# A change to a kernel

A Trainium2 kernel in raw Bass for eight cores. Each change is traced through the code before it is run; then its result is given, and at the end why.

## The reference

~~~python
import math
import jax, jax.numpy as jnp
from jax import lax
import numpy as np
D_MODEL = 1024
BATCH = 16
SEQ = 2048
DEPTH = 4
CHUNK = 64
D_MIX = D_MODEL
LRU_HEADS = 8
LRU_WIDTH = D_MIX // 2
LRU_HEAD_DIM = LRU_WIDTH // LRU_HEADS
SC_GROUPS = 8
SC_WIDTH = D_MIX - LRU_WIDTH
SC_GROUP_DIM = SC_WIDTH // SC_GROUPS
LRU_CONV = 4
SC_CONV = 3
MLP_CONV = 3
D_FF = 3 * D_MODEL
LRU_C = 8.0
IN_COLS = 2 * LRU_WIDTH + 3 * SC_WIDTH
EPS = 1e-6
kernel_name = "hybrid_rglru_shortconv_convffn_trunk"
def rms_norm(x, g):
    xf = x.astype(jnp.float32)
    y = xf * lax.rsqrt(jnp.mean(xf * xf, axis=-1, keepdims=True) + EPS)
    return (y * g.astype(jnp.float32)).astype(x.dtype)
def causal_dwconv(x, w, b=None):
    k_width = w.shape[0]
    s = x.shape[1]
    xp = jnp.pad(x, ((0, 0), (k_width - 1, 0), (0, 0)))
    y = xp[:, 0:s] * w[0]
    for k in range(1, k_width):
        y = y + xp[:, k:k + s] * w[k]
    if b is not None:
        y = y + b
    return y
def block_diag_linear(x, w, b):
    bsz, s, _ = x.shape
    h, dh, _ = w.shape
    xh = x.reshape(bsz, s, h, dh)
    y = jnp.einsum('bshd,hde->bshe', xh, w) + b
    return y.reshape(bsz, s, h * dh)
def linear_scan(a, b):
    def combine(left, right):
        a_l, b_l = left
        a_r, b_r = right
        return a_l * a_r, a_r * b_l + b_r
    _, h = lax.associative_scan(combine, (a, b), axis=1)
    return h
def rg_lru(x, w_a, b_a, w_x, b_x, lam):
    xf = x.astype(jnp.float32)
    r = jax.nn.sigmoid(block_diag_linear(xf, w_a.astype(jnp.float32), b_a.astype(jnp.float32)))
    i = jax.nn.sigmoid(block_diag_linear(xf, w_x.astype(jnp.float32), b_x.astype(jnp.float32)))
    log_a = -LRU_C * r * jax.nn.softplus(-lam.astype(jnp.float32))
    a = jnp.exp(log_a)
    mult = jnp.sqrt(jnp.clip(-jnp.expm1(2.0 * log_a), 0.0, None))
    h = linear_scan(a, mult * (i * xf))
    return h.astype(x.dtype)
def setup_inputs(seed: int = 0) -> dict:
    key = jax.random.key(seed)
    ks = jax.random.split(key, 24)
    f32 = jnp.float32
    def nrm(k, shape, fan_in):
        return jax.random.normal(k, shape, f32) * (fan_in ** -0.5)
    def gain(k, shape):
        return 1.0 + 0.05 * jax.random.normal(k, shape, f32)
    def bias(k, shape):
        return 0.01 * jax.random.normal(k, shape, f32)
    u = jax.random.uniform(ks[7], (DEPTH, LRU_WIDTH), f32, 0.9, 0.999)
    s = u ** (1.0 / LRU_C)
    lam = jnp.log(s) - jnp.log1p(-s)
    return {
        "x": jax.random.normal(ks[0], (BATCH, SEQ, D_MODEL), f32),
        "norm1_g": gain(ks[1], (DEPTH, D_MODEL)),
        "w_in": nrm(ks[2], (DEPTH, D_MODEL, IN_COLS), D_MODEL),
        "lru_conv_w": nrm(ks[3], (DEPTH, LRU_CONV, LRU_WIDTH), LRU_CONV),
        "lru_conv_b": bias(ks[4], (DEPTH, LRU_WIDTH)),
        "lru_w_a": nrm(ks[5], (DEPTH, LRU_HEADS, LRU_HEAD_DIM, LRU_HEAD_DIM), LRU_HEAD_DIM),
        "lru_b_a": bias(ks[6], (DEPTH, LRU_HEADS, LRU_HEAD_DIM)),
        "lru_w_x": nrm(ks[8], (DEPTH, LRU_HEADS, LRU_HEAD_DIM, LRU_HEAD_DIM), LRU_HEAD_DIM),
        "lru_b_x": bias(ks[9], (DEPTH, LRU_HEADS, LRU_HEAD_DIM)),
        "lru_lambda": lam,
        "sc_conv_w": nrm(ks[10], (DEPTH, SC_CONV, SC_WIDTH), SC_CONV),
        "lru_out_g": gain(ks[11], (DEPTH, LRU_WIDTH)),
        "sc_out_g": gain(ks[12], (DEPTH, SC_WIDTH)),
        "w_out": nrm(ks[13], (DEPTH, D_MIX, D_MODEL), D_MIX),
        "norm2_g": gain(ks[14], (DEPTH, D_MODEL)),
        "mlp_w_up": nrm(ks[15], (DEPTH, D_MODEL, D_FF), D_MODEL),
        "mlp_w_gate": nrm(ks[16], (DEPTH, D_MODEL, D_FF), D_MODEL),
        "mlp_conv_w": nrm(ks[17], (DEPTH, MLP_CONV, D_FF), MLP_CONV),
        "mlp_conv_b": bias(ks[18], (DEPTH, D_FF)),
        "mlp_w_down": nrm(ks[19], (DEPTH, D_FF, D_MODEL), D_FF),
        "final_g": gain(ks[20], (D_MODEL,)),
    }
def reference(x, norm1_g, w_in, lru_conv_w, lru_conv_b, lru_w_a, lru_b_a, lru_w_x, lru_b_x,
              lru_lambda, sc_conv_w, lru_out_g, sc_out_g, w_out, norm2_g, mlp_w_up, mlp_w_gate,
              mlp_conv_w, mlp_conv_b, mlp_w_down, final_g):
    h = x
    for l in range(DEPTH):
        u = rms_norm(h, norm1_g[l])
        proj = jnp.einsum('bsd,dc->bsc', u, w_in[l])
        o = 0
        lru_x = proj[..., o:o + LRU_WIDTH]; o += LRU_WIDTH
        lru_gate = proj[..., o:o + LRU_WIDTH]; o += LRU_WIDTH
        sc_b = proj[..., o:o + SC_WIDTH]; o += SC_WIDTH
        sc_c = proj[..., o:o + SC_WIDTH]; o += SC_WIDTH
        sc_v = proj[..., o:o + SC_WIDTH]
        xa = causal_dwconv(lru_x, lru_conv_w[l], lru_conv_b[l])
        ya = rg_lru(xa, lru_w_a[l], lru_b_a[l], lru_w_x[l], lru_b_x[l], lru_lambda[l])
        ya = ya * jax.nn.gelu(lru_gate, approximate=True)
        yb = sc_b * causal_dwconv(sc_c * sc_v, sc_conv_w[l])
        y = jnp.concatenate([rms_norm(ya, lru_out_g[l]), rms_norm(yb, sc_out_g[l])], axis=-1)
        h = h + jnp.einsum('bsc,cd->bsd', y, w_out[l])
        v = rms_norm(h, norm2_g[l])
        up = jnp.einsum('bsd,df->bsf', v, mlp_w_up[l])
        gate = jnp.einsum('bsd,df->bsf', v, mlp_w_gate[l])
        act = jax.nn.gelu(causal_dwconv(up, mlp_conv_w[l], mlp_conv_b[l]), approximate=True) * gate
        h = h + jnp.einsum('bsf,fd->bsd', act, mlp_w_down[l])
    return rms_norm(h, final_g)
~~~

## The kernel

This version passes the check below. Parts that the changes do not touch are left out, as marked.

~~~python
import numpy as np
from contextlib import ExitStack
import concourse.bass as bass
import concourse.mybir as mybir
from concourse.bass_utils import run_bass_kernel_spmd
F32 = mybir.dt.float32
BF16 = mybir.dt.bfloat16
AF = mybir.ActivationFunctionType
ALU = mybir.AluOpType
D = 1024
S = 2048
L = 4
NCORES = 8
SPC = 2
N = 512
NTS = S // N
KC = D // 128
NF = 24
EPS = 1e-6
SLOT = 1024
PIECE = 4 * SLOT
NPA = 7
NPM = 18
P_G1, P_CW, P_CB, P_BA, P_BX, P_LAM, P_SW, P_GA, P_GB, P_G2, P_MW, P_MB, P_FG = (
    0, 8, 24, 28, 32, 36, 40, 52, 56, 60, 68, 140, 164)
P_MD, P_M1, P_LD, P_L1, P_L2, P_SD, P_S1, NPV = 172, 220, 244, 256, 264, 268, 276, 280
SET_G = "gelu_apprx_tanh_and_others"
SET_E = "natural_log_exp_and_others"
class Eng:
    def __init__(self, name, h, sem, is_dma=False):
        self.name, self.h, self.sem, self.is_dma = name, h, sem, is_dma
        self.count = 0
        self.known = {}
        self.snaps = {}
class Buf:
    __slots__ = ("name", "w", "r", "ap")
    def __init__(self, name, ap=None):
        self.name = name
        self.ap = ap
        self.w = None
        self.r = {}
class Sched:
    def _deps(self, reads, writes):
        deps = {}
        def add(e, t):
            if e.is_dma:
                t = e.count
            if t > deps.get(e, 0):
                deps[e] = t
        for b in reads:
            if b.w is not None:
                add(*b.w)
        for b in writes:
            if b.w is not None:
                add(*b.w)
            for e, t in b.r.items():
                add(e, t)
        return deps
    def _wait(self, eng, deps):
        order = sorted(deps.items(), key=lambda it: it[0].is_dma)
        for e, t in order:
            if e is eng and eng.name == "pe":
                continue
            if t > eng.known.get(e, 0):
                eng.h.wait_ge(e.sem, t)
                self._learn(eng, e, t)
    def _learn(self, eng, e, t):
        known = eng.known
        if t > known.get(e, 0):
            known[e] = t
        for x, u in e.snaps.get(t, {}).items():
            if u > known.get(x, 0):
                known[x] = u
    def _mark(self, eng, tk, reads, writes):
        for b in reads:
            if tk > b.r.get(eng, 0):
                b.r[eng] = tk
        for b in writes:
            b.w = (eng, tk)
            b.r = {}
    def op(self, eng, reads, writes, fn):
        self._wait(eng, self._deps(reads, writes))
        ins = fn()
        eng.count += 1
        ins.then_inc(eng.sem, 1)
        eng.snaps[eng.count] = {x: u for x, u in eng.known.items() if x is not eng}
        self._mark(eng, eng.count, reads, writes)
    def dma(self, q, chan, reads, writes, fn):
        self._wait(q, self._deps(reads, writes))
        ins = fn()
        chan.count += 16
        ins.then_inc(chan.sem, 16)
        chan.snaps[chan.count] = {x: u for x, u in q.known.items() if x is not chan}
        self._mark(chan, chan.count, reads, writes)
class Pool:
    def __init__(self, name, bufs):
        self.name, self.bufs = name, bufs
        self.at = [0.0] * len(bufs)
        self.free = [True] * len(bufs)
    def best(self):
        i = None
        for k, f in enumerate(self.free):
            if f and (i is None or self.at[k] < self.at[i]):
                i = k
        return i
class Val:
    __slots__ = ("pool", "slot", "buf", "last_w", "since", "left", "end")
    def __init__(self, pool=None, buf=None):
        self.pool, self.buf = pool, buf
        self.slot = None
        self.last_w = None
        self.since = []
        self.left = 0
        self.end = 0.0
    @property
    def ap(self):
        return self.buf.ap
class Task:
    __slots__ = ("eng", "occ", "lat", "uses", "outs", "fn", "aset", "lane", "seq", "npred", "succ", "ready",
                 "start", "xfer", "tail")
class Graph:
    def __init__(self):
        self.tasks = []
    def add(self, eng, cost, uses, outs, fn, aset=None, lane=0, xfer=0.0, after=(), behind=None):
        t = Task()
        t.eng, (t.occ, t.lat) = eng, cost
        t.uses, t.outs, t.fn, t.aset, t.lane = uses, outs, fn, aset, lane
        t.seq = len(self.tasks)
        t.succ, t.npred, t.ready, t.xfer, t.tail = [], 0, 0.0, xfer, []
        if behind is not None:
            behind.tail.append(t)
            t.npred += 1
        preds = {}
        for v in uses:
            if v.last_w is not None:
                preds[v.last_w.seq] = v.last_w
        for v in outs:
            if v.last_w is not None:
                preds[v.last_w.seq] = v.last_w
            for r in v.since:
                preds[r.seq] = r
        for p in after:
            preds[p.seq] = p
        preds.pop(t.seq, None)
        for p in preds.values():
            p.succ.append(t)
            t.npred += 1
        for v in uses:
            v.since.append(t)
        for v in outs:
            v.last_w = t
            v.since = []
        for v in set(uses) | set(outs):
            v.left += 1
        self.tasks.append(t)
        return t
TABLE = 1.3
HOLD = 6.0
MARGIN = {0: 0.4, 1: 0.25}
def arrange(graph):
    engines = ("pe", "act", "dve", "pool", "sp")
    ready = {e: [] for e in engines}
    free = {e: 0.0 for e in engines}
# ... lines 164 to 170 left out
    def begin(t):
        at = t.ready
        if t.eng == "pe":
            at += MARGIN[t.lane]
        for v in t.outs:
            if v.pool is not None and v.slot is None:
                i = v.pool.best()
                if i is None:
                    return None
                if v.pool.at[i] > at:
                    at = v.pool.at[i]
        return at
# ... lines 183 to 207 left out
    while left:
# ... lines 209 to 247 left out
        for s in t.succ:
# ... lines 249 to 252 left out
            if s.npred == 0:
                ready[s.eng].append(s)
                touched.add(s.eng)
        for s in t.tail:
            if at > s.ready:
                s.ready = at
            s.npred -= 1
            if s.npred == 0:
                ready[s.eng].append(s)
                touched.add(s.eng)
        for x in touched:
            picks[x] = choose(x)
    graph.span = max(free.values())
    graph.busy = busy
    return order
C_MM = 0.2165
A_PS, A_PSB, A_PSS, A_SB, A_SBB, A_TINY = (0.50, 0.68), (0.59, 0.77), (0.68, 0.86), (0.54, 0.72), (0.71, 0.89), (0.18, 0.34)
G_TT = (1.2, 1.4)
FIRST = "dve"
HOW = ("dve", "dve", "dve")
V_TT, V_ST, V_SCAN, V_TINY = (0.61, 0.78), (0.67, 0.84), (1.20, 1.38), (0.11, 0.26)
def build_nc():
    nc = bass.Bass("TRN2", target_bir_lowering=False)
    es = ExitStack()
    def dram(name, shape, dt=F32, kind="ExternalInput"):
        return nc.dram_tensor(name, shape, dt, kind=kind).ap()
    xT = dram("xT", [SPC, D, S])
    pvec = dram("pvec", [128, L, NPV])
    bdw = dram("bdw", [128, L * 1024])
    w_a = dram("w_a", [L, NPA, 128, PIECE])
    w_m = dram("w_m", [L, NPM, 128, PIECE])
    yT = dram("yT", [SPC, D, S], kind="ExternalOutput")
    ca = dram("ca", [L, NPA, 128, PIECE], BF16, "Internal")
    cm = dram("cm", [L, NPM, 128, PIECE], BF16, "Internal")
    def sb(name, shape, dt=F32):
        return es.enter_context(nc.sbuf_tensor(name, shape, dt))
    def sem(name):
        return es.enter_context(nc.semaphore(name))
    eng = {
        "pe": Eng("pe", nc.tensor, sem("s_pe")),
        "act": Eng("act", nc.scalar, sem("s_act")),
        "dve": Eng("dve", nc.vector, sem("s_dve")),
        "pool": Eng("pool", nc.gpsimd, sem("s_pool")),
        "sp": Eng("sp", nc.sync, sem("s_sp")),
    }
    sc = Sched()
    def chan(name):
        return Eng(name, None, sem("c_" + name), is_dma=True)
    NTA, NTM, NRM, NRA = 13, 4, 5, 3
    h_sb = [sb(f"h{s}", [128, KC, N]) for s in range(SPC)]
    v_sb = [sb(f"v{s}", [128, KC, N], BF16) for s in range(SPC)]
    act_sb = sb("actb", [128, NF, N], BF16)
    yy_sb = sb("yy", [128, KC, N], BF16)
# ... lines 306 to 327 left out
    ps_t = [es.enter_context(nc.psum_tensor(f"ps{i}", [128, N], F32)) for i in range(8)]
    def pool(name, tiles):
        return Pool(name, [Buf(f"{name}{i}", t) for i, t in enumerate(tiles)])
# ... lines 331 to 333 left out
    p_rm, p_ra = pool("rm", rm_sb), pool("ra", ra_sb)
    def fixed(name):
        return Val(buf=Buf(name))
    hv = [[fixed(f"h{s}_{k}") for k in range(KC)] for s in range(SPC)]
    vv = [[fixed(f"v{s}_{k}") for k in range(KC)] for s in range(SPC)]
    av = [fixed(f"a{f}") for f in range(NF)]
    yv = [fixed(f"y{k}") for k in range(KC)]
    v_tlu = [[fixed(f"tlu{s}_{f}") for f in range(NF)] for s in range(SPC)]
    v_tll = [[fixed(f"tll{s}_{j}") for j in range(4)] for s in range(SPC)]
    v_tlc = [[fixed(f"tlc{s}_{j}") for j in range(4)] for s in range(SPC)]
    v_cru = [[fixed(f"cru{s}_{l}") for l in range(L)] for s in range(SPC)]
    v_crl = [[fixed(f"crl{s}_{l}") for l in range(L)] for s in range(SPC)]
    v_crc = [[fixed(f"crc{s}_{l}") for l in range(L)] for s in range(SPC)]
    v_sth = [[[fixed(f"sth{s}_{l}_{j}") for j in range(4)] for l in range(L)] for s in range(SPC)]
    v_scr, v_pv, v_der, v_tmp, v_cst, v_ones = (fixed(n) for n in
                                               ("scr", "pv", "der", "tmp", "cst", "ones"))
    v_bd = [fixed(f"bd{l}") for l in range(L)]
    v_ca = [[fixed(f"ca{l}_{p}") for p in range(NPA)] for l in range(L)]
    v_cm = [[fixed(f"cm{l}_{p}") for p in range(NPM)] for l in range(L)]
    c_pv, c_bd = chan("pv"), [chan(f"bd{l}") for l in range(L)]
    c_x = [[chan(f"x{s}_{k}") for k in range(KC)] for s in range(SPC)]
    c_rm, c_sm = [chan(f"rm{i}") for i in range(NRM)], [chan(f"sm{i}") for i in range(NRM)]
    c_rf = [chan(f"rf{i}") for i in range(NRM)]
    c_ru = [chan(f"ru{i}") for i in range(NRA)]
    c_ra, c_sa = [chan(f"ra{i}") for i in range(NRA)], [chan(f"sa{i}") for i in range(NRA)]
    c_out = [chan(f"out{i}") for i in range(NTA)]
    g = Graph()
    def bufs(vals):
        return [v.buf for v in vals]
    def op(e, cost, reads, writes, fn, aset=None, lane=0):
        def go():
            sc.op(eng[e], bufs(reads), bufs(writes), fn)
        return g.add(e, cost, reads, writes, go, aset, lane)
    def mm(n, reads, bank, pairs, lane, start=True, stop=True, after=()):
        def go():
            pe = eng["pe"]
            sc._wait(pe, sc._deps(bufs(reads), [bank.buf]))
            ins = None
            for i, (lhsT, rhs) in enumerate(pairs()):
                ins = nc.tensor.matmul(bank.ap[:, :], lhsT, rhs, start=(start and i == 0),
                                       stop=(stop and i == n - 1))
            pe.count += 1
            ins.then_inc(pe.sem, 1)
            pe.snaps[pe.count] = {x: u for x, u in pe.known.items() if x is not pe}
            sc._mark(pe, pe.count, bufs(reads), [bank.buf])
        occ = n * C_MM
        g.add("pe", (occ, occ + 0.25), reads, [bank], go, None, lane, 0.0, after)
    def dma(q, ch, reads, writes, fn, xfer, lane=0, behind=None):
        def go():
            sc.dma(eng[q], ch(), bufs(reads), bufs(writes), fn)
        return g.add(q, (0.55, 0.6) if q == "pool" else (0.08, 0.1), reads, writes, go, None, lane, xfer, (), behind)
    def pcol(l, c):
        return pv_sb[:, l, c:c + 1]
    def dcol(l, i, j):
        return der_sb[:, l, i, j:j + 1]
    vec, sca, ten = nc.vector, nc.scalar, nc.tensor
    def stt(reads, writes, out, in0, scalar, in1, op0=ALU.mult, op1=ALU.add, lane=0, cost=V_ST):
        op("dve", cost, reads, writes, lambda: vec.scalar_tensor_tensor(
            out=out(), in0=in0(), scalar=scalar, in1=in1(), op0=op0, op1=op1), None, lane)
    def tt(reads, writes, out, in0, in1, alu, lane=0, cost=V_TT):
        return op("dve", cost, reads, writes, lambda: vec.tensor_tensor(out=out(), in0=in0(), in1=in1(), op=alu), None, lane)
    def act(reads, writes, out, in_, func, cost, aset=None, lane=0, bias=None, scale=None):
        kw = {}
        if bias is not None:
            kw["bias"] = bias
        if scale is not None:
            kw["scale"] = scale
        op("act", cost, reads, writes, lambda: sca.activation(out=out(), in_=in_(), func=func, **kw), aset, lane)
    dma("sp", lambda: c_pv, [], [v_pv], lambda: nc.sync.dma_start(out=pv_sb[:, :, :], in_=pvec), 1.0)
    def load_x(s, t, held=()):
        for k in range(KC):
            dma("sp", lambda k=k: c_x[s][k], list(held), [hv[s][k]], lambda k=k: nc.sync.dma_start(
                out=h_sb[s][:, k, :], in_=xT[s, k * 128:(k + 1) * 128, t * N:(t + 1) * N]), 0.9)
# ... lines 407 to 411 left out
    lam = pv_sb[:, :, P_LAM:P_LAM + 4]
    op("act", A_TINY, [v_pv], [v_tmp], lambda: sca.activation(
        out=tmp_sb[:, :, :], in_=lam, func=AF.Exp, scale=-1.0), SET_E)
    op("act", A_TINY, [v_tmp, v_cst], [v_tmp], lambda: sca.activation(
        out=tmp_sb[:, :, :], in_=tmp_sb[:, :, :], func=AF.Ln, bias=cst_sb[:, 1:2], scale=1.0), SET_E)
    for idx, col in ((0, P_BA), (1, P_BX)):
        op("dve", V_TINY, [v_pv], [v_der], lambda idx=idx, col=col: vec.tensor_scalar(
            out=der_sb[:, :, idx, :], in0=pv_sb[:, :, col:col + 4], scalar1=0.5, scalar2=None, op0=ALU.mult))
    for idx, mul in ((2, 4.0), (3, -4.0)):
        op("dve", V_TINY, [v_tmp], [v_der], lambda idx=idx, mul=mul: vec.tensor_scalar(
            out=der_sb[:, :, idx, :], in0=tmp_sb[:, :, :], scalar1=mul, scalar2=None, op0=ALU.mult))
    def halves(ap):
        return ap.rearrange("p (a b) -> p a b", b=2048)
    def load_bd(l, held):
        dma("pool", lambda: c_bd[l], held, [v_bd[l]], lambda: nc.gpsimd.dma_start(
            out=bd_sb[:, l, :, :, :].rearrange("p g j c -> p (g j c)"), in_=bdw[:, l * 1024:(l + 1) * 1024]), 1.8)
    last = {}
    def ring(first, l, count, pl, src, cache, vc, cl, cs, lane, cf):
        out = []
        for p in range(count):
            if first:
                early = lane == 0 and l == 0
                pool_, land, keep = (p_rm, c_rf, c_sm) if early and p >= NRA else (pl, cf, cs)
                v = Val(pool=pool_)
                behind = last.get("first" if l == 0 else pl)
                held = [hv[0][5]] if early and p == 0 else []
                d = dma("pool", lambda v=v, land=land: land[v.slot], held, [v], lambda v=v, p=p: nc.gpsimd.dma_start(
                    out=halves(v.ap[:, :]), in_=halves(src[l, p])), 6.2, lane, behind)
                last[pl] = last["first"] = d
                if lane == 0 and p == 0:
                    load_bd(l, [])
                if early and p == NRA:
                    load_x(1, 0, [v])
                dma("sp", lambda v=v, keep=keep: keep[v.slot], [v], [vc[l][p]], lambda v=v, p=p: nc.sync.dma_start(
                    out=cache[l, p], in_=v.ap[:, :]), 3.2, lane)
            else:
                v = Val(pool=pl)
                behind = last.get(pl)
                last[pl] = dma("sp", lambda v=v: cl[v.slot], [vc[l][p]], [v], lambda v=v, p=p: nc.sync.dma_start(
                    out=v.ap[:, :], in_=cache[l, p]), 3.2, lane, behind)
            out.append(v)
        return out
    def wslot(pieces, i, c):
        v = pieces[i // 4]
        o = (i % 4) * SLOT + c * 128
        return v.ap[:, o:o + 128]
    def stats(srcs, scale, lane=0, how="pool"):
        n = len(srcs)
        e, cost_add = ((nc.gpsimd, G_TT) if how == "pool" else (nc.vector, V_TT))
        acc = Val(pool=p_ac) if how != "pe" else None
        bank = Val(pool=p_ps) if how == "pe" else None
        prev = None
        for i, (sv, ap, cost) in enumerate(srcs):
            q = Val(pool=p_sq)
            act([sv], [q], lambda q=q: q.ap[:, :], lambda ap=ap: ap, AF.Square, cost, None, lane)
            if how == "pe":
                mm(1, [v_ones, q], bank, lambda q=q: [(ones_sb[:, :], q.ap[:, :])], lane, i == 0, i == n - 1)
                continue
            if i == 0:
                prev = q
                continue
            out = acc if i < n - 1 else Val(pool=p_sq)
            op(how, cost_add, [prev, q], [out], lambda a=prev, b=q, o=out: e.tensor_tensor(
                out=o.ap[:, :], in0=a.ap[:, :], in1=b.ap[:, :], op=ALU.add), None, lane)
            prev = out
        if how != "pe":
            bank = Val(pool=p_ps)
            mm(1, [v_ones, prev], bank, lambda: [(ones_sb[:, :], prev.ap[:, :])], lane)
        rs = Val(pool=p_ta)
        act([bank, v_cst], [rs], lambda: rs.ap[:, :], lambda: bank.ap[:, :], AF.Ln, A_PSB, SET_E, lane,
            bias=cst_sb[:, 0:1], scale=scale)
        act([rs], [rs], lambda: rs.ap[:, :], lambda: rs.ap[:, :], AF.Exp, A_SB, SET_E, lane, scale=-0.5)
        return rs
    def norm_h(s, l, gcol, how):
        rs = stats([(hv[s][k], h_sb[s][:, k, :], A_SB) for k in range(KC)], 1.0 / D, how=how)
        for k in range(KC):
            stt([hv[s][k], rs, v_pv], [vv[s][k]], lambda k=k: v_sb[s][:, k, :], lambda k=k: h_sb[s][:, k, :],
                pcol(l, gcol + k), lambda: rs.ap[:, :], ALU.mult, ALU.mult)
    done = []
    def phase_a(s, t, l):
        first = s == 0 and t == 0
        w = ring(first, l, NPA, p_ra, w_a, ca, v_ca, c_ra, c_sa, 0, c_ru)
        norm_h(s, l, P_G1, ("pe" if l == 0 else HOW[0]) if t == 0 else HOW[0])
        def proj(j, blk):
            bank = Val(pool=p_ps)
            i = j * 5 + blk
            mm(KC, [w[i // 4]] + vv[s], bank,
                lambda: [(wslot(w, i, k), v_sb[s][:, k, :]) for k in range(KC)], 0, after=window)
            return bank
        for j in range(4):
            window = done[-2] if len(done) > 1 else ()
            bl = proj(j, 0)
            x = Val(pool=p_ta)
            if t < NTS - 1:
                act([bl], [v_tll[s][j]], lambda j=j: tl_lx[s][:, j, :], lambda bl=bl: bl.ap[:, N - 3:N], AF.Copy, A_TINY)
            act([bl, v_pv], [x], lambda x=x: x.ap[:, :], lambda bl=bl: bl.ap[:, :], AF.Identity, A_PSS,
                bias=pcol(l, P_CB + j), scale=pcol(l, P_CW + j * 4 + 3))
            for k in (2, 1, 0):
# ... lines 510 to 573 left out
        if t < NTS - 1:
            def small(reads, writes, out, in0, in1, alu):
                tt(reads, writes, lambda: out, lambda: in0, lambda: in1, alu, cost=V_TINY)
            tl, cr = tl_lx[s], cr_lx[s][:, l, :, :]
            small(v_tll[s] + [v_pv], [v_crl[s][l]], cr, tl[:, :, :],
                  pv_sb[:, l, P_LD:P_LD + 12].rearrange("p (j c) -> p j c", c=3), ALU.mult)
            s8 = scr[:, 0:8].rearrange("p (j c) -> p j c", c=2)
            small(v_tll[s] + [v_pv], [v_scr], s8, tl[:, :, 1:3],
                  pv_sb[:, l, P_L1:P_L1 + 8].rearrange("p (j c) -> p j c", c=2), ALU.mult)
            small([v_scr], [v_crl[s][l]], cr[:, :, 0:2], cr[:, :, 0:2], s8, ALU.add)
            s4 = scr[:, 8:12].rearrange("p (j c) -> p j c", c=1)
            small(v_tll[s] + [v_pv], [v_scr], s4, tl[:, :, 2:3],
                  pv_sb[:, l, P_L2:P_L2 + 4].rearrange("p (j c) -> p j c", c=1), ALU.mult)
            small([v_scr], [v_crl[s][l]], cr[:, :, 0:1], cr[:, :, 0:1], s4, ALU.add)
            tl, cr = tl_cv[s], cr_cv[s][:, l, :, :]
            small(v_tlc[s] + [v_pv], [v_crc[s][l]], cr, tl[:, :, :],
                  pv_sb[:, l, P_SD:P_SD + 8].rearrange("p (j c) -> p j c", c=2), ALU.mult)
            small(v_tlc[s] + [v_pv], [v_scr], s4, tl[:, :, 1:2],
                  pv_sb[:, l, P_S1:P_S1 + 4].rearrange("p (j c) -> p j c", c=1), ALU.mult)
            small([v_scr], [v_crc[s][l]], cr[:, :, 0:1], cr[:, :, 0:1], s4, ALU.add)
        for grp, gcol in ((1, P_GB), (0, P_GA)):
            rs = stats([(yv[grp * 4 + j], yy_sb[:, grp * 4 + j, :], A_SB) for j in range(4)], 1.0 / 512, how=FIRST if first else HOW[1])
            for j in range(4):
                k = grp * 4 + j
                stt([yv[k], rs, v_pv], [yv[k]], lambda k=k: yy_sb[:, k, :], lambda k=k: yy_sb[:, k, :],
                    pcol(l, gcol + j), lambda rs=rs: rs.ap[:, :], ALU.mult, ALU.mult)
        for oc in range(KC):
            bank = Val(pool=p_ps)
            i = 20 + oc
            mm(KC, [w[i // 4]] + yv, bank, lambda i=i: [(wslot(w, i, k), yy_sb[:, k, :]) for k in range(KC)], 0)
            tt([bank, hv[s][oc]], [hv[s][oc]], lambda oc=oc: h_sb[s][:, oc, :], lambda oc=oc: h_sb[s][:, oc, :],
               lambda bank=bank: bank.ap[:, :], ALU.add)
        norm_h(s, l, P_G2, FIRST if first else HOW[2])
    def phase_m(s, t, l):
        first = s == 0 and t == 0
        w = ring(first, l, NPM, p_rm, w_m, cm, v_cm, c_rm, c_sm, 1, c_rf)
        gates = {}
        def up(f, which):
            bank = Val(pool=p_ps)
            i = 2 * f + which
            mm(KC, [w[i // 4]] + vv[s], bank,
                lambda: [(wslot(w, i, k), v_sb[s][:, k, :]) for k in range(KC)], 1)
            return bank
        def pre(f):
            b = up(f, 0)
            a = Val(pool=p_tm)
            if t < NTS - 1:
                act([b], [v_tlu[s][f]], lambda: tl_up[s][:, f, :], lambda: b.ap[:, N - 2:N], AF.Copy, A_TINY, lane=1)
            act([b, v_pv], [a], lambda: a.ap[:, :], lambda: b.ap[:, :], AF.Identity, A_PSS, lane=1,
                bias=pcol(l, P_MB + f), scale=pcol(l, P_MW + f * 3 + 2))
            for k in (1, 0):
                o = 2 - k
                stt([b, a, v_pv], [a], lambda o=o: a.ap[:, o:N], lambda o=o: b.ap[:, 0:N - o],
                    pcol(l, P_MW + f * 3 + k), lambda o=o: a.ap[:, o:N], lane=1)
            if t > 0:
                tt([a, v_cru[s][l]], [a], lambda: a.ap[:, 0:2], lambda: a.ap[:, 0:2],
                   lambda: cr_up[s][:, l, f, :], ALU.add, lane=1, cost=V_TINY)
            act([a], [a], lambda: a.ap[:, :], lambda: a.ap[:, :], AF.Gelu_apprx_tanh, A_SB, SET_G, lane=1)
            return a
        def post(f, a):
            b = up(f, 1)
            tt([a, b], [av[f]], lambda: act_sb[:, f, :], lambda: a.ap[:, :], lambda: b.ap[:, :], ALU.mult, lane=1)
        held = {}
        for f in range(NF):
            held[f] = pre(f)
            if f > 0:
                post(f - 1, held[f - 1])
        post(NF - 1, held[NF - 1])
        if t < NTS - 1:
            tl, cr = tl_up[s], cr_up[s][:, l, :, :]
            tt(v_tlu[s] + [v_pv], [v_cru[s][l]], lambda: cr, lambda: tl[:, :, :],
               lambda: pv_sb[:, l, P_MD:P_MD + 48].rearrange("p (f c) -> p f c", c=2), ALU.mult, lane=1, cost=V_TINY)
            s24 = scr[:, 0:NF].rearrange("p (f c) -> p f c", c=1)
            tt(v_tlu[s] + [v_pv], [v_scr], lambda: s24, lambda: tl[:, :, 1:2],
               lambda: pv_sb[:, l, P_M1:P_M1 + 24].rearrange("p (f c) -> p f c", c=1), ALU.mult, lane=1, cost=V_TINY)
            tt([v_scr], [v_cru[s][l]], lambda: cr[:, :, 0:1], lambda: cr[:, :, 0:1], lambda: s24, ALU.add, lane=1,
               cost=V_TINY)
        for oc in range(KC):
            bank = Val(pool=p_ps)
            for lo, hi in ((0, 16), (16, 24)):
                sl = sorted({(48 + oc * 3 + f // 8) // 4 for f in range(lo, hi)})
                mm(hi - lo, [w[i] for i in sl] + av[lo:hi], bank, lambda lo=lo, hi=hi, oc=oc: [
                    (wslot(w, 48 + oc * 3 + f // 8, f % 8), act_sb[:, f, :]) for f in range(lo, hi)],
                    1, lo == 0, hi == NF)
            tt([bank, hv[s][oc]], [hv[s][oc]], lambda oc=oc: h_sb[s][:, oc, :], lambda oc=oc: h_sb[s][:, oc, :],
               lambda bank=bank: bank.ap[:, :], ALU.add, lane=1)
    def final(s, t):
        alone = s == 1 and t == NTS - 1
        if alone:
            op("act", A_TINY, [v_cst], [v_tmp], lambda: sca.activation(
                out=tmp_sb[:, 0, 0:1], in_=cst_sb[:, 1:2], func=AF.Exp), SET_E)
        rs = stats([(hv[s][k], h_sb[s][:, k, :], A_SB) for k in range(KC)], 1.0 / D, how="pe" if alone else HOW[0])
        for k in range(KC):
            o = Val(pool=p_ta)
            if alone:
                act([hv[s][k], v_pv], [o], lambda o=o: o.ap[:, :], lambda k=k: h_sb[s][:, k, :], AF.Copy, A_SBB,
                    scale=pcol(0, P_FG + k))
                e = ("dve", nc.vector, V_TT) if k % 3 else ("pool", nc.gpsimd, (1.25, 1.45))
                op(e[0], e[2], [o, rs], [o], lambda o=o, e=e: e[1].tensor_tensor(
                    out=o.ap[:, :], in0=o.ap[:, :], in1=rs.ap[:, :], op=ALU.mult))
            else:
                stt([hv[s][k], rs, v_pv], [o], lambda o=o: o.ap[:, :], lambda k=k: h_sb[s][:, k, :],
                    pcol(0, P_FG + k), lambda: rs.ap[:, :], ALU.mult, ALU.mult)
            dma("sp", lambda o=o: c_out[o.slot], [o], [], lambda o=o, k=k: nc.sync.dma_start(
                out=yT[s, k * 128:(k + 1) * 128, t * N:(t + 1) * N], in_=o.ap[:, :]), 0.9)
        if t < NTS - 1:
            load_x(s, t + 1)
    for t in range(NTS):
        for l in range(L):
            phase_a(0, t, l)
            if l > 0 or t > 0:
                phase_m(1, t if l > 0 else t - 1, (l - 1) % L)
                if l == 0:
                    final(1, t - 1)
            phase_a(1, t, l)
            phase_m(0, t, l)
            if l == L - 1:
                final(0, t)
    phase_m(1, NTS - 1, L - 1)
    final(1, NTS - 1)
    order = arrange(g)
    for t in order:
        if isinstance(t, str):
            sca.preload_act_table_set(t)
        else:
            t.fn()
    for c in c_out:
        if c.count:
            nc.sync.wait_ge(c.sem, c.count)
    es.close()
    nc_graph.append((g, order))
    return nc
nc_graph = []
def pack_params(inp):
    pv = np.zeros((128, L, NPV), np.float32)
    def ch(v, n):
        return np.ascontiguousarray(v.reshape(n, 128).T)
    for l in range(L):
# ... lines 712 to 744 left out
BLK_OFFS = (0, 512, 1536, 2048, 1024)
# ... lines 746 to 765 left out
    def pieces(x, n):
        return np.ascontiguousarray(x.reshape(L, n, 4, 128, 1024).transpose(0, 1, 3, 2, 4)).reshape(L, n, 128, PIECE)
# ... lines 768 to 775 left out
_NC_CACHE = {}
# ... lines 777 to 797 left out
~~~

## The check

Each version is built for the chip and then run in the instruction-level simulator with its race detector on. The run must end, and the outputs must be finite and agree with the reference within bounds. A version can fail by a data race, a semaphore race, a deadlock, NaN or inf, wrong values, a read of memory that it has not written, or a refusal by the build. The simulator fills memory that was never written with NaN and refuses most reads of bytes that still belong to an earlier tile.

## Change 1, to the kernel above

~~~diff
--- before.py
+++ after.py
@@ -14,6 +14,7 @@
 SPC = 2
 N = 512
 NTS = S // N
+PAIR = 2
 KC = D // 128
 NF = 24
 EPS = 1e-6
@@ -30,6 +31,7 @@
     def __init__(self, name, h, sem, is_dma=False):
         self.name, self.h, self.sem, self.is_dma = name, h, sem, is_dma
         self.count = 0
+        self.ordered = False
         self.known = {}
         self.snaps = {}
 class Buf:
@@ -43,7 +45,7 @@
     def _deps(self, reads, writes):
         deps = {}
         def add(e, t):
-            if e.is_dma:
+            if e.is_dma and not e.ordered:
                 t = e.count
             if t > deps.get(e, 0):
                 deps[e] = t
@@ -85,8 +87,8 @@
         ins.then_inc(eng.sem, 1)
         eng.snaps[eng.count] = {x: u for x, u in eng.known.items() if x is not eng}
         self._mark(eng, eng.count, reads, writes)
-    def dma(self, q, chan, reads, writes, fn):
-        self._wait(q, self._deps(reads, writes))
+    def dma(self, q, chan, reads, writes, fn, pace=()):
+        self._wait(q, self._deps(list(reads) + list(pace), writes))
         ins = fn()
         chan.count += 16
         ins.then_inc(chan.sem, 16)
@@ -121,14 +123,14 @@
 class Graph:
     def __init__(self):
         self.tasks = []
-    def add(self, eng, cost, uses, outs, fn, aset=None, lane=0, xfer=0.0, after=(), behind=None):
+    def add(self, eng, cost, uses, outs, fn, aset=None, lane=0, xfer=0.0, after=(), behind=(), pace=()):
         t = Task()
         t.eng, (t.occ, t.lat) = eng, cost
         t.uses, t.outs, t.fn, t.aset, t.lane = uses, outs, fn, aset, lane
         t.seq = len(self.tasks)
         t.succ, t.npred, t.ready, t.xfer, t.tail = [], 0, 0.0, xfer, []
-        if behind is not None:
-            behind.tail.append(t)
+        for b in {id(x): x for x in behind if x is not None}.values():
+            b.tail.append(t)
             t.npred += 1
         preds = {}
         for v in uses:
@@ -141,6 +143,9 @@
                 preds[r.seq] = r
         for p in after:
             preds[p.seq] = p
+        for v in pace:
+            if v.last_w is not None:
+                preds[v.last_w.seq] = v.last_w
         preds.pop(t.seq, None)
         for p in preds.values():
             p.succ.append(t)
@@ -268,7 +273,6 @@
 C_MM = 0.2165
 A_PS, A_PSB, A_PSS, A_SB, A_SBB, A_TINY = (0.50, 0.68), (0.59, 0.77), (0.68, 0.86), (0.54, 0.72), (0.71, 0.89), (0.18, 0.34)
 G_TT = (1.2, 1.4)
-FIRST = "dve"
 HOW = ("dve", "dve", "dve")
 V_TT, V_ST, V_SCAN, V_TINY = (0.61, 0.78), (0.67, 0.84), (1.20, 1.38), (0.11, 0.26)
 def build_nc():
@@ -284,6 +288,7 @@
     yT = dram("yT", [SPC, D, S], kind="ExternalOutput")
     ca = dram("ca", [L, NPA, 128, PIECE], BF16, "Internal")
     cm = dram("cm", [L, NPM, 128, PIECE], BF16, "Internal")
+    hs = dram("hs", [SPC, PAIR, D, N], F32, "Internal")
     def sb(name, shape, dt=F32):
         return es.enter_context(nc.sbuf_tensor(name, shape, dt))
     def sem(name):
@@ -350,6 +355,12 @@
     v_bd = [fixed(f"bd{l}") for l in range(L)]
     v_ca = [[fixed(f"ca{l}_{p}") for p in range(NPA)] for l in range(L)]
     v_cm = [[fixed(f"cm{l}_{p}") for p in range(NPM)] for l in range(L)]
+    v_hs = [[[fixed(f"hs{s}_{t}_{k}") for k in range(KC)] for t in range(PAIR)] for s in range(SPC)]
+    v_turn = [fixed(f"turn{i}") for i in range(2)]
+    c_hs = [[chan(f"hs{s}_{k}") for k in range(KC)] for s in range(SPC)]
+    c_bg = [chan(f"bg{i}") for i in range(2)]
+    for c in c_bg:
+        c.ordered = True
     c_pv, c_bd = chan("pv"), [chan(f"bd{l}") for l in range(L)]
     c_x = [[chan(f"x{s}_{k}") for k in range(KC)] for s in range(SPC)]
     c_rm, c_sm = [chan(f"rm{i}") for i in range(NRM)], [chan(f"sm{i}") for i in range(NRM)]
@@ -378,10 +389,10 @@
             sc._mark(pe, pe.count, bufs(reads), [bank.buf])
         occ = n * C_MM
         g.add("pe", (occ, occ + 0.25), reads, [bank], go, None, lane, 0.0, after)
-    def dma(q, ch, reads, writes, fn, xfer, lane=0, behind=None):
+    def dma(q, ch, reads, writes, fn, xfer, lane=0, behind=(), pace=()):
         def go():
-            sc.dma(eng[q], ch(), bufs(reads), bufs(writes), fn)
-        return g.add(q, (0.55, 0.6) if q == "pool" else (0.08, 0.1), reads, writes, go, None, lane, xfer, (), behind)
+            sc.dma(eng[q], ch(), bufs(reads), bufs(writes), fn, bufs(pace))
+        return g.add(q, (0.55, 0.6) if q == "pool" else (0.08, 0.1), reads, writes, go, None, lane, xfer, (), behind, pace)
     def pcol(l, c):
         return pv_sb[:, l, c:c + 1]
     def dcol(l, i, j):
@@ -426,31 +437,46 @@
         dma("pool", lambda: c_bd[l], held, [v_bd[l]], lambda: nc.gpsimd.dma_start(
             out=bd_sb[:, l, :, :, :].rearrange("p g j c -> p (g j c)"), in_=bdw[:, l * 1024:(l + 1) * 1024]), 1.8)
     last = {}
-    def ring(first, l, count, pl, src, cache, vc, cl, cs, lane, cf):
+    def ring(k, l, count, pl, src, cache, vc, cl, cs, lane, cf):
         out = []
         for p in range(count):
-            if first:
-                early = lane == 0 and l == 0
+            early = lane == 0 and k == 0
+            fresh = early or (lane == 1 and k < 3 and p < (NPM, 12, 6)[k])
+            kept = early or (lane == 1 and p >= (12, 6, 0)[k]) if fresh else False
+            if fresh:
                 pool_, land, keep = (p_rm, c_rf, c_sm) if early and p >= NRA else (pl, cf, cs)
                 v = Val(pool=pool_)
-                behind = last.get("first" if l == 0 else pl)
                 held = [hv[0][5]] if early and p == 0 else []
-                d = dma("pool", lambda v=v, land=land: land[v.slot], held, [v], lambda v=v, p=p: nc.gpsimd.dma_start(
-                    out=halves(v.ap[:, :]), in_=halves(src[l, p])), 6.2, lane, behind)
+                d = dma("pool", lambda v=v, land=land: land[v.slot], [], [v], lambda v=v, p=p: nc.gpsimd.dma_start(
+                    out=halves(v.ap[:, :]), in_=halves(src[l, p])), 6.2, lane, (last.get("first"), last.get(pool_)), held)
+                last[pool_] = d
                 last[pl] = last["first"] = d
-                if lane == 0 and p == 0:
+                if early and p == 0:
                     load_bd(l, [])
                 if early and p == NRA:
                     load_x(1, 0, [v])
-                dma("sp", lambda v=v, keep=keep: keep[v.slot], [v], [vc[l][p]], lambda v=v, p=p: nc.sync.dma_start(
-                    out=cache[l, p], in_=v.ap[:, :]), 3.2, lane)
+                if kept:
+                    dma("sp", lambda v=v, keep=keep: keep[v.slot], [v], [vc[l][p]], lambda v=v, p=p: nc.sync.dma_start(
+                        out=cache[l, p], in_=v.ap[:, :]), 3.2, lane)
             else:
                 v = Val(pool=pl)
                 behind = last.get(pl)
+                assert vc[l][p].last_w is not None
                 last[pl] = dma("sp", lambda v=v: cl[v.slot], [vc[l][p]], [v], lambda v=v, p=p: nc.sync.dma_start(
-                    out=v.ap[:, :], in_=cache[l, p]), 3.2, lane, behind)
+                    out=v.ap[:, :], in_=cache[l, p]), 3.2, lane, (behind,))
             out.append(v)
         return out
+    todo = [(l, src, cache, vc, p) for l in range(1, L)
+            for src, cache, vc, n in ((w_a, ca, v_ca, NPA), (w_m, cm, v_cm, NPM)) for p in range(n)]
+    def convert(pace):
+        if not todo:
+            return
+        l, src, cache, vc, p = todo.pop(0)
+        i = len(todo) % 2
+        last["first"] = dma("pool", lambda: c_bg[i], [], [vc[l][p], v_turn[i]], lambda: nc.gpsimd.dma_start(
+            out=halves(cache[l, p]), in_=halves(src[l, p])), 6.2, 1, (last["first"],), pace)
+        if p == 0 and src is w_a:
+            load_bd(l, [])
     def wslot(pieces, i, c):
         v = pieces[i // 4]
         o = (i % 4) * SLOT + c * 128
@@ -488,10 +514,9 @@
             stt([hv[s][k], rs, v_pv], [vv[s][k]], lambda k=k: v_sb[s][:, k, :], lambda k=k: h_sb[s][:, k, :],
                 pcol(l, gcol + k), lambda: rs.ap[:, :], ALU.mult, ALU.mult)
     done = []
-    def phase_a(s, t, l):
-        first = s == 0 and t == 0
-        w = ring(first, l, NPA, p_ra, w_a, ca, v_ca, c_ra, c_sa, 0, c_ru)
-        norm_h(s, l, P_G1, ("pe" if l == 0 else HOW[0]) if t == 0 else HOW[0])
+    def phase_a(k, s, t, l):
+        w = ring(k, l, NPA, p_ra, w_a, ca, v_ca, c_ra, c_sa, 0, c_ru)
+        norm_h(s, l, P_G1, "pe" if k < 2 else HOW[0])
         def proj(j, blk):
             bank = Val(pool=p_ps)
             i = j * 5 + blk
@@ -592,7 +617,7 @@
                   pv_sb[:, l, P_S1:P_S1 + 4].rearrange("p (j c) -> p j c", c=1), ALU.mult)
             small([v_scr], [v_crc[s][l]], cr[:, :, 0:1], cr[:, :, 0:1], s4, ALU.add)
         for grp, gcol in ((1, P_GB), (0, P_GA)):
-            rs = stats([(yv[grp * 4 + j], yy_sb[:, grp * 4 + j, :], A_SB) for j in range(4)], 1.0 / 512, how=FIRST if first else HOW[1])
+            rs = stats([(yv[grp * 4 + j], yy_sb[:, grp * 4 + j, :], A_SB) for j in range(4)], 1.0 / 512, how=HOW[1])
             for j in range(4):
                 k = grp * 4 + j
                 stt([yv[k], rs, v_pv], [yv[k]], lambda k=k: yy_sb[:, k, :], lambda k=k: yy_sb[:, k, :],
@@ -603,10 +628,9 @@
             mm(KC, [w[i // 4]] + yv, bank, lambda i=i: [(wslot(w, i, k), yy_sb[:, k, :]) for k in range(KC)], 0)
             tt([bank, hv[s][oc]], [hv[s][oc]], lambda oc=oc: h_sb[s][:, oc, :], lambda oc=oc: h_sb[s][:, oc, :],
                lambda bank=bank: bank.ap[:, :], ALU.add)
-        norm_h(s, l, P_G2, FIRST if first else HOW[2])
-    def phase_m(s, t, l):
-        first = s == 0 and t == 0
-        w = ring(first, l, NPM, p_rm, w_m, cm, v_cm, c_rm, c_sm, 1, c_rf)
+        norm_h(s, l, P_G2, HOW[2])
+    def phase_m(k, s, t, l):
+        w = ring(k, l, NPM, p_rm, w_m, cm, v_cm, c_rm, c_sm, 1, c_rf)
         gates = {}
         def up(f, which):
             bank = Val(pool=p_ps)
@@ -638,6 +662,8 @@
             held[f] = pre(f)
             if f > 0:
                 post(f - 1, held[f - 1])
+                if k > 1 and (f % (2 if k < 4 else 3) == 1 or (k, f) == (3, 22)):
+                    convert([av[f - 1]])
         post(NF - 1, held[NF - 1])
         if t < NTS - 1:
             tl, cr = tl_up[s], cr_up[s][:, l, :, :]
@@ -660,7 +686,7 @@
     def final(s, t):
         alone = s == 1 and t == NTS - 1
         if alone:
-            op("act", A_TINY, [v_cst], [v_tmp], lambda: sca.activation(
+            op("act", A_TINY, [v_cst, av[NF - 1]], [v_tmp], lambda: sca.activation(
                 out=tmp_sb[:, 0, 0:1], in_=cst_sb[:, 1:2], func=AF.Exp), SET_E)
         rs = stats([(hv[s][k], h_sb[s][:, k, :], A_SB) for k in range(KC)], 1.0 / D, how="pe" if alone else HOW[0])
         for k in range(KC):
@@ -668,29 +694,39 @@
             if alone:
                 act([hv[s][k], v_pv], [o], lambda o=o: o.ap[:, :], lambda k=k: h_sb[s][:, k, :], AF.Copy, A_SBB,
                     scale=pcol(0, P_FG + k))
-                e = ("dve", nc.vector, V_TT) if k % 3 else ("pool", nc.gpsimd, (1.25, 1.45))
-                op(e[0], e[2], [o, rs], [o], lambda o=o, e=e: e[1].tensor_tensor(
-                    out=o.ap[:, :], in0=o.ap[:, :], in1=rs.ap[:, :], op=ALU.mult))
+                tt([o, rs], [o], lambda o=o: o.ap[:, :], lambda o=o: o.ap[:, :], lambda: rs.ap[:, :], ALU.mult)
             else:
                 stt([hv[s][k], rs, v_pv], [o], lambda o=o: o.ap[:, :], lambda k=k: h_sb[s][:, k, :],
                     pcol(0, P_FG + k), lambda: rs.ap[:, :], ALU.mult, ALU.mult)
             dma("sp", lambda o=o: c_out[o.slot], [o], [], lambda o=o, k=k: nc.sync.dma_start(
                 out=yT[s, k * 128:(k + 1) * 128, t * N:(t + 1) * N], in_=o.ap[:, :]), 0.9)
-        if t < NTS - 1:
-            load_x(s, t + 1)
-    for t in range(NTS):
-        for l in range(L):
-            phase_a(0, t, l)
-            if l > 0 or t > 0:
-                phase_m(1, t if l > 0 else t - 1, (l - 1) % L)
-                if l == 0:
-                    final(1, t - 1)
-            phase_a(1, t, l)
-            phase_m(0, t, l)
-            if l == L - 1:
-                final(0, t)
-    phase_m(1, NTS - 1, L - 1)
-    final(1, NTS - 1)
+    steps = [(s, t, l) for l in range(L) for t in range(PAIR) for s in range(SPC)]
+    steps += [(s, t, l) for t in range(PAIR, NTS) for l in range(L) for s in range(SPC)]
+    def swap(k):
+        s, t, l = steps[k]
+        if l == L - 1:
+            final(s, t)
+        if k + 2 >= len(steps):
+            return
+        _, t2, l2 = steps[k + 2]
+        if (t2, l2) == (t, l + 1):
+            return
+        if l < L - 1:
+            for c in range(KC):
+                dma("sp", lambda c=c: c_hs[s][c], [hv[s][c]], [v_hs[s][t][c]], lambda c=c: nc.sync.dma_start(
+                    out=hs[s, t, c * 128:(c + 1) * 128, :], in_=h_sb[s][:, c, :]), 0.9)
+        if l2 == 0:
+            load_x(s, t2)
+            return
+        for c in range(KC):
+            dma("sp", lambda c=c: c_x[s][c], [v_hs[s][t2][c]], [hv[s][c]], lambda c=c: nc.sync.dma_start(
+                out=h_sb[s][:, c, :], in_=hs[s, t2, c * 128:(c + 1) * 128, :]), 0.9)
+    for k in range(len(steps) + 1):
+        if k < len(steps):
+            phase_a(k, *steps[k])
+        if k > 0:
+            phase_m(k - 1, *steps[k - 1])
+            swap(k - 1)
     order = arrange(g)
     for t in order:
         if isinstance(t, str):
~~~

### Trace

1. Hunks in order:
   - `PAIR = 2`.
   - `Eng.ordered`, and its exemption in `_deps`.
   - `Sched.dma` gains `pace`.
   - `Graph.add` takes several `behind` tasks, plus `pace`.
   - `FIRST` is removed (it held "dve").
   - DRAM scratch `hs` [2,2,1024,512] fp32.
   - New `v_hs`, `v_turn`, 16 channels `c_hs`, 2 ordered channels `c_bg`.
   - The `dma` helper passes the new arguments.
   - `ring` is indexed by step `k`, with `fresh` and `kept`; `convert` is new.
   - `phase_a` and `phase_m` take `k`; `convert` is called in the `f` loop.
   - `final` gains a read of `av[23]`, moves its multiplies to the vector engine and drops its load.
   - The main loop becomes `steps` with `swap`.

2. Ordered channels. Question: can a wait for an intermediate value of `c_bg[i]` be met by a mixture of two DMAs? The Trainium skill's DMA page warns that two DMAs in flight on one semaphore can do exactly that. `convert` writes `[vc[l][p], v_turn[i]]`, so the second convert on channel i finds `v_turn[i].w = (c_bg[i], 16)`, and Pool waits for 16 before issuing. Channel i thus has one DMA in flight: 16 is wholly the first, 32 wholly the second. With `i = len(todo) % 2` (74 left → 0, 73 → 1, 72 → 0), each channel alternates and carries its own turn value. The exact threshold is sound.

3. The other channels keep `t = e.count`. `c_hs[s][c]` carries a spill for t=0, then one for t=1. Between them a load writes `hv[s][c]`, and it must wait for the spill's read recorded in `hv.r`. That wait is on the same SP queue, so the increments are serial. `c_x[s][c]` loads all write `hv[s][c]`, so WAW orders them.

4. Layer-0 weights in `ring`, lane 0. At k=0 all 7 pieces are fresh and kept; k=1 reads `ca[0]`.
   - Lane 1, k=0: 18 fresh, p 12..17 kept.
   - k=1: p 0..11 fresh, 6..11 kept; p 12..17 read back from the cache.
   - k=2: p 0..5 fresh and kept; 6..17 read back.
   - k=3: all 18 read back.

   The conditional parses as `(early or ...) if fresh else False`, and the tuple indexing is guarded by `k < 3`. Every cached read has a writer.

5. Layers 1 to 3. `todo` holds 3 × 25 = 75. In `phase_m` k=2, f = 1,3,..,23 gives 12 converts; k=3 gives 12 plus f=22, so 13. Later phases give f = 1,4,..,22, which is 8 each. The trace order is `phase_a(k)` before `phase_m(k-1)`.
   - `phase_a(4)` comes after `phase_m(2)`, whose 12 cover `ca[1]` 0..6 and `cm[1]` 0..4. `phase_m(4)` comes after `phase_m(3)`, total 25, so `cm[1]` is complete.
   - `phase_a(8)` follows `phase_m(6)`: 25+24 = 49, covering `ca[2]` and 17 of `cm[2]`. `phase_m(8)` follows `phase_m(7)`: 57, covering `cm[2][17]` and all of `ca[3]`.
   - `phase_m(10)` brings 75 after two converts, before `phase_a(12)` needs layer 3.

   The `assert vc[l][p].last_w is not None` therefore holds everywhere. `load_bd` for layers 1, 2, 3 falls in `phase_m` 2, 4 and 7, ahead of steps 4, 8 and 12.

6. Legality of the convert DMA: fp32 DRAM to bf16 DRAM, issued by `nc.gpsimd`. The DMA page requires a cast to be issued from GpSimd. `halves` gives [128,2,2048] on both sides and the whole 128 × 4096 piece is written. SP's later read depends on `vc[l][p].w` and waits for the full increment.

7. `pace`: waits on a producer without recording a reader. Could the paced DMA wait for a later rewrite of `av[f-1]` and cycle? Emission is in the order `arrange` returns, and `_deps` names only work already emitted; such a wait adds delay, never a cycle. Its bytes are not read, so the unrecorded read protects nothing. `hv[0][5]` as pace is the same.

8. `behind` chains. `last["first"]` is set by the first `ring`, before any `convert`, so no missing key. Pieces drawn from `p_rm` alternate between Pool and SP, yet each follows `last[p_rm]` (fresh ones also `last["first"]`): k=0 p17, k=1 p0..11, SP p12..17, k=2 p0. Slots are requested in consumption order, so a later piece cannot occupy the slot an earlier one needs. At k=0 pieces 3..6 take four of five `rm` slots before `phase_m(0)`. The choosing code in `arrange` is partly left out; no guess is made about it.

9. `swap`.
   - k=0, (0,0,0): the next step of s=0 is (0,1,0); spill `hs[0,0]`, then `load_x(0,1)`.
   - k=2, (0,1,0): next (0,0,1); spill `hs[0,1]`, reload `hs[0,0]`.
   - k=12, (0,0,3): `final`, no spill, reload `hs[0,1]` written at k=10.
   - k=14: `final`, `load_x(0,2)`.
   - k=16: next is (0,2,1), in place, returns.
   - k=30 and 31: return after `final`.

   A reload reads `v_hs[s][t2][c]`, so it waits on the spill that wrote it, and writes `hv[s][c]`, so it waits for the norm, residual and spill readers.

10. Carried state. `cr_*`, `sth` are indexed by (s, l). For layer 0, the sequence t=0, t=1, then t=2 at step 16 keeps time rising per pair, and the same holds for layers 1 to 3. `tl_*` and `scr` are shared but tracked through their values. `vv[s]` written in `phase_a(k)` is read by `phase_m(k)`, traced before `phase_a(k+2)` rewrites it.

11. Names. In `phase_a` the loops reuse `k`, but `ring` and `norm_h` consumed the step index before that. `phase_m` keeps it intact because `pre` has its own `k`. Lines 510 to 573 of `phase_a` are left out; whether they name the removed `first` cannot be seen, and the verdict does not rest on it.

12. `final`: the vector multiply `[o, rs] -> o` has same-index SBUF operands and a tracked write. The extra `av[23]` read only delays a tiny ACT op. Semaphores grow from 63 by 18 to 81; SBUF gains nothing in the printed lines.

13. The riskiest access is the SP read of a cache piece converted in the background with an exact count on `c_bg`; `[vc[l][p], v_turn[i]]` closes it by allowing one DMA per channel. No failing access was followed to an end, so the forecast is that the version passes, with the residue in lines left out.

Verdict before the run: it passes the check (chance of passing: 88 in 100).

### Result

The version passed the check. It also gave the right result on a Trainium2 chip.

## Why change 1 passed

A near version produced NaN or inf:

~~~text
NonfiniteError: cm has 524288 nan elements, 100%
~~~

From that version to this one (the hunks that bear on the fault; 6 others are left out):

~~~diff
--- before.py
+++ after.py
@@ -461,6 +462,7 @@
                 v = Val(pool=pl)
                 behind = last.get(pl)
+                assert vc[l][p].last_w is not None
                 last[pl] = dma("sp", lambda v=v: cl[v.slot], [vc[l][p]], [v], lambda v=v, p=p: nc.sync.dma_start(
-                    out=v.ap[:, :], in_=cache[l, p]), 3.2, lane, behind)
+                    out=v.ap[:, :], in_=cache[l, p]), 3.2, lane, (behind,))
             out.append(v)
         return out
@@ -661,5 +663,5 @@
             if f > 0:
                 post(f - 1, held[f - 1])
-                if k > 1 and f % (2 if k < 4 else 3) == 1:
+                if k > 1 and (f % (2 if k < 4 else 3) == 1 or (k, f) == (3, 22)):
                     convert([av[f - 1]])
         post(NF - 1, held[NF - 1])
~~~

The weakest place was the supply of background conversions. A `cm` or `ca` piece whose `last_w` is empty gives its reader no dependency on a write of that piece, so the producing `convert` must be traced before the `ring` that reads the piece.

Layer 1 needs 7 + 18 = 25 pieces before `phase_m(4)`. `phase_m(2)` gives 12 (f = 1, 3, .., 23). `phase_m(3)` gives 12 and, through `(k, f) == (3, 22)`, one more: 25, so `cm[1]` 17 is covered. Layers 2 and 3 have slack (57 of 50 before `phase_m(8)`; all 75 during `phase_m(10)`).

The near version has only 24. Its `phase_m(4)` reads piece 17 first; the later conversion even waits for that read. The message's 524288 elements are 128 × 4096, exactly one piece, and all NaN, which is the check's stated filling of unwritten memory. The message gives no indices; the piece is likely `cm[1]` 17. The new `assert vc[l][p].last_w is not None` would have stopped that version at build (not run). The layer-0 rule of this version writes all 18 `cm` pieces before they are read from the cache, and no hunk printed here changes it. The deciding rule is the code's own producer count.

The trace in hindsight. Step 5 decided it: its 12, 13 and then 8 conversions per phase, and totals 25, 49, 57 and 75, recount correctly against 7 + 18 pieces per layer, and it names the assert. It did not remark that layer 1 closes with no slack, which the near version shows; step 13 put the riskiest access at the ordered `c_bg` count instead, which step 2 closes. The 63 + 18 = 81 semaphores of step 12 also recount from the printed lines. Step 8 leaned on the partly left-out `arrange` and step 11 on the left-out part of `phase_a`; the pass settles both doubts for this version.

To carry over. When weights are converted into a cache by calls spread over loop trips, count the calls traced before each first reader against the pieces it needs; a reader with no recorded writer gets no wait for the piece's data.
